# A change to a kernel

A Trainium2 kernel in raw Bass. Each change is traced through the code before it is run; then its result is given, and at the end why.

## The inputs

From the reference program:

~~~python
D_MODEL = 2048
BATCH = 1
SEQ = 256
DEPTH = 2
N_MIXERS = 4
DEEPNORM_ALPHA = (2.0 * DEPTH) ** 0.25
DEEPNORM_BETA = (8.0 * DEPTH) ** -0.25
LN_EPS = 1e-5
D_FF = 4 * D_MODEL
NEG_INF = -1e30
LRU_WIDTH = D_MODEL
LRU_BLOCKS = 8
LRU_BLOCK_W = LRU_WIDTH // LRU_BLOCKS
CONV_WIDTH = 4
LRU_C = 8.0
ATTN_HEAD_DIM = 128
ATTN_HEADS = D_MODEL // ATTN_HEAD_DIM
MOBA_BLOCK = 256
MOBA_TOPK = 3
MOBA_Q_CHUNK = 16
ROPE_THETA = 500000.0
ROPE_DIM = ATTN_HEAD_DIM // 4
RWKV_HEAD_DIM = 64
RWKV_HEADS = D_MODEL // RWKV_HEAD_DIM
RWKV_DECAY_LORA = 96
RWKV_AAA_LORA = 96
RWKV_GATE_LORA = 256
RWKV_LNX_EPS = 64e-5
POOL_WINDOWS = (2, 4, 8, 16)
POOL_GROUPS = len(POOL_WINDOWS)
POOL_GROUP_W = D_MODEL // POOL_GROUPS
kernel_name = "hybrid_rglru_moba_rwkv7_pool_deepnorm"
~~~

The reference program's inputs, by name, type and shape:

~~~text
x: float32 [1, 256, 2048]
ln_g: float32 [2, 2, 2048]
ln_b: float32 [2, 2, 2048]
mlp_w1: float32 [2, 2048, 8192]
mlp_w2: float32 [2, 8192, 2048]
rg_w_in: float32 [1, 2048, 4096]
rg_conv_w: float32 [1, 4, 2048]
rg_conv_b: float32 [1, 2048]
rg_gate_a_w: float32 [1, 8, 256, 256]
rg_gate_a_b: float32 [1, 8, 256]
rg_gate_x_w: float32 [1, 8, 256, 256]
rg_gate_x_b: float32 [1, 8, 256]
rg_lambda: float32 [1, 2048]
rg_w_out: float32 [1, 2048, 2048]
moba_w_qkv: float32 [1, 2048, 6144]
moba_w_out: float32 [1, 2048, 2048]
rwkv_mu: float32 [0, 6, 2048]
rwkv_w_rkv: float32 [0, 3, 2048, 2048]
rwkv_w0: float32 [0, 2048]
rwkv_w_w1: float32 [0, 2048, 96]
rwkv_w_w2: float32 [0, 96, 2048]
rwkv_a0: float32 [0, 2048]
rwkv_a_w1: float32 [0, 2048, 96]
rwkv_a_w2: float32 [0, 96, 2048]
rwkv_g_w1: float32 [0, 2048, 256]
rwkv_g_w2: float32 [0, 256, 2048]
rwkv_k_k: float32 [0, 2048]
rwkv_k_a: float32 [0, 2048]
rwkv_r_k: float32 [0, 32, 64]
rwkv_lnx_g: float32 [0, 2048]
rwkv_lnx_b: float32 [0, 2048]
rwkv_w_out: float32 [0, 2048, 2048]
pool_w: float32 [0, 4, 512, 512]
pool_scale: float32 [0, 2048]
~~~

## The kernel

This version passes the check below. Parts that the changes do not touch are left out, as marked.

~~~python
from contextlib import ExitStack
import numpy as np
import concourse.bass as bass
from concourse import mybir
F32 = mybir.dt.float32
F32R = mybir.dt.float32r
ALU = mybir.AluOpType
ACT = mybir.ActivationFunctionType
AX_X = mybir.AxisListType.X
P = 128
T = 256
D = 2048
NC = D // P
HALVES = T // P
GROUP = 4
NG = NC // GROUP
COLS = GROUP * P
KCH = 2
BLOCKS = NC // KCH
BLK = KCH * COLS
STAGE = 4
SPLITS = 8
AHEAD = 7
D_FF = 8192
SLABS = D_FF // D
# ... lines 26 to 33 left out
QK_SCALE = 128 ** -0.5
# ... lines 35 to 37 left out
B_G = B_GATES + BLOCKS
B_RO = B_G + NG * BLOCKS
B_MLP0 = B_RO + NG * BLOCKS
B_QKV = B_MLP0 + 2 * SLABS * NG * BLOCKS
B_MO = B_QKV + 3 * NG * BLOCKS
B_MLP1 = B_MO + NG * BLOCKS
B_END = B_MLP1 + 2 * SLABS * NG * BLOCKS
SLAB_BLOCKS = 2 * NG * BLOCKS
T_U, T_G, T_RO, T_MLP0, T_MO, T_MLP1 = 0, 4, 8, 12, 44, 48
R_X, R_CONV, R_RO, R_LN0, R_SQ0, R_LN1, R_ATT, R_LN2, R_SQ1 = 0, 8, 16, 24, 32, 64, 72, 80, 88
LATE = AHEAD + BLOCKS - 1
START = AHEAD + 2
NEXT = LATE + 3
STEPS = 2 * NG
# ... lines 52 to 57 stand in the diff
def build_trunk(nc, x, ln_g, ln_b, mlp_w1, mlp_w2, rg_w_in, rg_conv_w, rg_conv_b, rg_gate_a_w,
                rg_gate_a_b, rg_gate_x_w, rg_gate_x_b, rg_lambda, rg_w_out, moba_w_qkv, moba_w_out,
                rope, out):
    with ExitStack() as ctx:
        def sb(name, shape, dt=F32):
            return ctx.enter_context(nc.sbuf_tensor(name, shape, dt))
        def sem(name):
            return ctx.enter_context(nc.semaphore(name))
        xin = sb("xin", [P, NC, 2, T], F32R)
        hid = sb("hid", [P, NC, 2, T], F32R)
        gate = sb("gate", [P, NC * T])
        f1 = sb("f1", [P, NC * T])
        f2 = sb("f2", [P, NC * T])
        f3 = sb("f3", [P, NC * T])
        wst = sb("wst", [P, STAGE, BLK])
        wh = sb("wh", [P, SPLITS, BLK], F32R)
        wl = sb("wl", [P, SPLITS, BLK], F32R)
        prm = sb("prm", [P, 256])
        ident = sb("ident", [P, P])
        eps = sb("eps", [P, 1])
        ones = sb("ones", [P, P])
        maskt = sb("maskt", [P, 3 * P])
# ... lines 80 to 83 left out
        tok = sb("tok", [P, 3, HALVES])
        stat = sb("stat", [P, 4, 8])
        ps = ctx.enter_context(nc.psum_tensor("ps", [P, 8, 512], F32))
# ... lines 87 to 90 left out
        qg = f3[:, 0:1024].rearrange("p (c t) -> p c t", t=T)
        kg = f3[:, 1024:2048].rearrange("p (c t) -> p c t", t=T)
        vg = f3[:, 2048:3072].rearrange("p (a n) -> p a n", a=HALVES)
        rot = f3[:, 3072:4096].rearrange("p (c t) -> p c t", t=T)
        sqr = f2[:, 0:1024].rearrange("p (q n) -> p q n", q=GROUP)
# ... lines 96 to 102 stand in the diff
        diag = f2[:, 0:4 * P].rearrange("p (h k n) -> p h k n", h=HALVES, k=2)
        norm_t = f3[:, :].rearrange("p (c t) -> p c t", t=T)
        std, rstd, shift = tok[:, 0, :], tok[:, 1, :], tok[:, 2, :]
# ... lines 106 to 112 left out
        wl_done = sem("wl_done")
        mm_done = sem("mm_done")
        pair_ready = sem("pair_ready")
        psum_free = sem("psum_free")
# ... lines 117 to 126 left out
        hl_copied = sem("hl_copied")
# ... lines 128 to 142 left out
        prepped = sem("prepped")
# ... lines 144 to 153 left out
        ln_inv = sem("ln_inv")
        z_dve = sem("z_dve")
        z_pool = sem("z_pool")
# ... lines 157 to 162 stand in the diff
        att_link = sem("att_link")
        bias_ready = sem("bias_ready")
# ... lines 165 to 172 stand in the diff
        out_link = sem("out_link")
        q_ready = sem("q_ready")
        out_shift = sem("out_shift")
        diag_ready = sem("diag_ready")
        out_sum = sem("out_sum")
        out_act = sem("out_act")
        out_done = sem("out_done")
# ... lines 180 to 185 stand in the diff
            return ps[:, 4 + k % 4, :].rearrange("p (c t) -> p c t", t=T)
        def cols_of(w, first):
            return w.rearrange("(b k p) n -> b p k n", k=KCH, p=P)[:, :, :, bass.ds(first, COLS)]
        block = ctx.enter_context(nc.Block())
        @block.sync
        def _(sp):
            def load_block(src, kb, b):
                slot = kb % STAGE
                if b is not None:
                    sp.wait_ge(wl_done, b - (STAGE - 1))
                sp.dma_start(wst[:, slot, :].rearrange("p (k n) -> p k n", k=KCH), src)\
                  .then_inc(stage_full[slot], 16)
            def load_turn(w, col, b, also={}):
                col = sp.snap(col)
                src = cols_of(w, col)
                for kb in range(BLOCKS):
                    if kb in also:
                        also[kb]()
                    load_block(src[kb], kb, b + kb)
# ... lines 205 to 247 left out
            def load_mlp(layer, b0, sq0, free):
# ... lines 249 to 262 left out
                def load_w2_pair(s, b, also):
                    slab = sp.snap(s + 0)
                    for n, (t, kb) in enumerate(W2_ORDER):
                        if n in also:
                            also[n]()
                        src = w2[bass.ds(slab, 1), kb * KCH * P:(kb + 1) * KCH * P, t * COLS:(t + 1) * COLS]
                        load_block(src.rearrange("s (k p) n -> p (s k) n", p=P), n, b + n)
                with sp.Fori(0, SLABS) as s:
# ... lines 271 to 274 left out
                    for t in range(2, NG):
                        load_turn(mlp_w1[layer], s * D + t * COLS, b0 + s * SLAB_BLOCKS + t * BLOCKS, squares(t - 2))
                    bw = b0 + NG * BLOCKS + s * SLAB_BLOCKS
                    load_w2_pair(s, bw, {**squares(2), **{BLOCKS + n: f for n, f in squares(3).items()}})
                    with sp.Fori(2, NG) as t:
# ... lines 280 to 291 stand in the diff
                for g in range(1, NG):
                    sp.wait_ge(out_done, h * (NG - 1) + g)
                    cols = slice(g * COLS, (g + 1) * COLS)
                    sp.dma_start(out[0, h * P:(h + 1) * P, cols], res[:, h, cols]).then_inc(stored, 16)
            sp.wait_ge(stored, 16 * HALVES * NG)
        @block.gpsimd
        def _(pool):
            pool.memset(ident[:, :], 0.0).then_inc(consts, 1)
            pool.memset(ones[:, :], 1.0 / D).then_inc(consts, 1)
            pool.memset(maskt[:, :], 0.0).then_inc(consts, 1)
# ... lines 302 to 315 left out
        def _(pe):
            one_by_one = [(n, low) for n in range(GROUP) for low in range(2)]
            by_twos = [(n, low) for m in range(0, GROUP, 2) for low in range(2) for n in (m, m + 1)]
            def turn(src, half, b, ready, between={}, halved=False):
                dst = banks(half)
                for kb in range(BLOCKS):
                    if kb in between:
                        between[kb]()
                    pe.wait_ge(pair_ready, ready + (kb + 1))
                    if halved and kb == 0:
                        pe.wait_ge(first_lo, 1)
                    else:
                        pe.wait_ge(wl_done, b + kb + 1)
                    for c in range(kb * KCH, (kb + 1) * KCH):
                        if halved and c == 1:
                            pe.wait_ge(wl_done, 1)
                        s = c // KCH % SPLITS
                        for n, low in (by_twos if kb == 0 else one_by_one):
                            w = slice(c % KCH * COLS + n * P, c % KCH * COLS + (n + 1) * P)
                            if low:
                                mm = pe.matmul(dst[:, n, 0:T], wl[:, s, w], src[:, c, 0, :],
                                               start=False, stop=(c == NC - 1))
# ... lines 338 to 357 stand in the diff
                    for kb in range(BLOCKS):
                        if a == 0:
                            pe.wait_ge(pair_ready, ready + (kb + 1))
# ... lines 361 to 367 stand in the diff
                                norm_unit(n, 0, kb - 3)
                    if a == 0:
                        mm.then_inc(ln_half, 1)
            def pair(src, b, ready, free):
                for j in range(2):
                    pe.wait_ge(psum_free, free + (j - 1))
                    turn(src, j, b + j * BLOCKS, ready)
            def input_pair(k):
                pe.wait_ge(x_loaded[k], 16)
                if k >= 4:
                    pe.wait_ge(pair_ready, R_X + k - 3)
# ... lines 379 to 403 left out
            for gt in range(4):
# ... lines 405 to 409 left out
                for half in range(2):
# ... lines 411 to 414 left out
                    for nl in range(2):
                        n = (gt // 2) * 4 + half * 2 + nl
                        for vc in range(2):
                            o = half * 4 + nl * 2 + vc
                            o_ap = dst[:, o // 2, (o % 2) * T:(o % 2 + 1) * T]
                            for kk in range(2):
# ... lines 421 to 424 left out
                                mm = pe.matmul(o_ap, wl[:, s, w], hid[:, c, 0, :], start=False,
                                               stop=(kk == 1))
                    mm.then_inc(mm_done, 1)
            pe.wait_ge(sig_done, 3)
            with pe.Fori(0, NG // 2) as h:
                for j in range(2):
                    if j == 1:
                        pe.wait_ge(sig_done, 4)
                    pe.wait_ge(psum_free, h * 2 + (T_G + j - 1))
                    turn(xin, j, B_G + h * (2 * BLOCKS) + j * BLOCKS, R_X)
# ... lines 435 to 441 stand in the diff
                    if g < 2:
                        pe.wait_ge(z_dve, Z_DVE * n + g + 1)
# ... lines 444 to 450 left out
                        pe.wait_ge(v_done, STEPS * n + g + 1)
                for q in range(GROUP):
# ... lines 453 to 496 stand in the diff
                        pe.wait_ge(h0_ready, NG * n + kb // 2 + 1)
                    pe.wait_ge(pair_ready, ready + (kb + 1))
                    pe.wait_ge(wl_done, b + kb + 1)
                    for c in range(kb * KCH, (kb + 1) * KCH):
                        for part, low in ((0, 0), (1, 0), (0, 1)):
                            for a in range(HALVES):
# ... lines 503 to 508 stand in the diff
                pe.wait_ge(q_ready, 1)
                for h in range(HALVES):
                    pe.matmul(ps[:, h, :], ident[:, :], bias_row[:, 0:COLS], start=True, stop=False)
# ... lines 512 to 516 left out
            def last_pair(b, ready, free, n):
                pe.wait_ge(psum_free, free - 1)
                token_turn(hid, 0, b, ready)
                pe.wait_ge(psum_free, free)
                last_token_turn(b + BLOCKS, ready, n)
                if n == 3:
# ... lines 523 to 548 stand in the diff
                               ready_h + s * (2 * NG), free + NG + s * (2 * NG) + 2)
                def w1(s):
                    with pe.Fori(0, NG // 2) as h:
# ... lines 552 to 558 left out
                out = b0 + NG * BLOCKS + s * SLAB_BLOCKS
                free_out = free + NG + s * 2 * NG
                w2_pair(s)
# ... lines 562 to 614 stand in the diff
        def _(act):
            def split_hi(b, turn_no, off):
                slot = off % STAGE
                act.wait_ge(stage_full[slot], turn_no * (16 * BLOCKS // STAGE) + 16 * (off // STAGE + 1))
                if not (isinstance(b, int) and b + off < SPLITS):
                    act.wait_ge(mm_done, b + (off - (SPLITS - 1)))
                act.activation(wh[:, off % SPLITS, :], wst[:, slot, :], ACT.Copy).then_inc(wh_done, 1)
            def splits(b, turn_no, lo=AHEAD, hi=AHEAD + BLOCKS):
                for off in range(lo, hi):
                    split_hi(b, turn_no, off)
            def take_hl(half, b, dst, done):
                act.wait_ge(mm_done, b + BLOCKS)
                act.activation(dst, banks(half)[:, :, T:2 * T], ACT.Copy).then_inc(done, 1)
            first = cols_of(rg_w_in[0], D)
# ... lines 629 to 732 left out
            def last_pair(b, no, n):
# ... lines 734 to 750 left out
                if n == 3:
                    output_half(1)
                    for h in range(HALVES):
                        act.wait_ge(out_sum, h + 1)
                        act.activation(res[:, h, 0:COLS], ps[:, h, :], ACT.Copy).then_inc(out_act, 1)
                        act.wait_ge(out_act, h + 1)
                        act.dma_start(out[0, h * P:(h + 1) * P, 0:COLS], res[:, h, 0:COLS]).then_inc(stored, 16)
                    return
                norm_value(n, 0, 3)
                for g in range(NG):
                    norm_value(n, 1, g)
# ... lines 762 to 770 stand in the diff
                    act.wait_ge(sq_turned, sq + s * NG + t + 1)
                    act.activation(hid[:, t * GROUP:(t + 1) * GROUP, 0, :], sq_t, ACT.Copy).then_inc(sq_hi, 1)
                def w1_turns(s):
                    for t in range(NG):
                        b, no = b0 + s * SLAB_BLOCKS + t * BLOCKS, b0 // BLOCKS + s * (2 * NG) + t
# ... lines 776 to 779 left out
                        act.wait_ge(mm_done, b + BLOCKS)
                        if t:
                            act.wait_ge(sq_turned, sq + s * NG + t)
                        for a in range(HALVES):
                            by_part = sqr.rearrange("p q (c a r) -> p a c q r", c=GROUP, a=HALVES)[:, a]
# ... lines 785 to 798 left out
                if n == 3:
                    act.wait_ge(prepped, NG * (n + 1))
                    for dst, src in ((gain_row, ln_g), (bias_row, ln_b)):
                        act.dma_start(dst, src[1, 1:2, :].to_broadcast([P, D])).then_inc(rows_loaded, 16)
                w1_turns(s)
                w2_turns(s, 2)
                out = b0 + NG * BLOCKS + s * SLAB_BLOCKS + 2 * BLOCKS
# ... lines 806 to 840 stand in the diff
        def _(dve):
            def split_lo(b, off):
                dve.wait_ge(wh_done, b + (off + 1))
                if not (isinstance(b, int) and b + off < SPLITS):
                    dve.wait_ge(mm_done, b + (off - (SPLITS - 1)))
                dve.tensor_tensor(wl[:, off % SPLITS, :], wst[:, off % STAGE, :], wh[:, off % SPLITS, :],
                                  ALU.subtract).then_inc(wl_done, 1)
            def splits(b, lo=AHEAD, hi=AHEAD + BLOCKS):
                for off in range(lo, hi):
                    split_lo(b, off)
            def add_hh(half, dst, copied, n):
                dve.wait_ge(copied, n)
                return dve.tensor_tensor(dst, dst, banks(half)[:, :, 0:T], ALU.add)
# ... lines 854 to 982 left out
            def cols_for(g):
                return slice(g * COLS, (g + 1) * COLS)
            def prepare(n, g):
                if n < 0:
                    dve.wait_ge(x_again[g], 16)
                    dve.tensor_scalar(res[:, :, cols_for(g)], res[:, :, cols_for(g)], ALPHA, None, ALU.mult)\
                       .then_inc(prepped, 1)
                else:
                    dve.wait_ge(rows_loaded, 32 * (n + 1))
                    dve.wait_ge(xt_done, STEPS * (n + 2))
                    dve.scalar_tensor_tensor(
                        out=res[:, :, cols_for(g)], in0=res[:, :, cols_for(g)], scalar=ALPHA,
                        in1=gain_row[:, cols_for(g)].unsqueeze(1).to_broadcast([P, HALVES, COLS]),
                        op0=ALU.mult, op1=ALU.mult).then_inc(res_link, 1)
                    dve.wait_ge(res_link, NG * n + g + 1)
                    dve.scalar_tensor_tensor(
                        out=res[:, :, cols_for(g)],
                        in0=bias_row[:, cols_for(g)].unsqueeze(1).to_broadcast([P, HALVES, COLS]), scalar=ALPHA,
                        in1=res[:, :, cols_for(g)], op0=ALU.mult, op1=ALU.add).then_inc(prepped, 1)
            def add_turn(half, b, cols):
                dve.wait_ge(mm_done, b + BLOCKS)
                dve.tensor_tensor(res[:, :, cols], res[:, :, cols], banks(half)[:, 0:HALVES, :], ALU.add)\
                   .then_inc(psum_free, 1)
            def statistics(g, free):
                dve.wait_ge(psum_free, free)
                for h in range(HALVES):
                    dve.bn_stats(bnst[:, h, g, :], res[:, h, cols_for(g)]).then_inc(ln_stat, 1)
            def last_turn(b, free, n):
# ... lines 1011 to 1083 left out
                splits(b, BLOCKS + 4, BLOCKS + 5)
                split_norm(1, 2)
                splits(b, BLOCKS + 5, BLOCKS + 6)
# ... lines 1087 to 1095 stand in the diff
                        last_turn(b, free + t, n)
                        return
                    splits(b, START, LATE)
                    dve.wait_ge(prepped, NG * n + t + 1)
# ... lines 1100 to 1102 left out
            def mlp(b0, sq, free, n):
# ... lines 1104 to 1155 left out
                for t in range(NG):
# ... lines 1157 to 1168 left out
                    if n == 3 and t == 0:
                        dve.wait_ge(rows_loaded, 32 * 4)
                        dve.wait_ge(ln_stat, 8 * n + HALVES)
                        dve.tensor_tensor(res[:, :, cols_for(0)], res[:, :, cols_for(0)],
                                          gain_row[:, cols_for(0)].unsqueeze(1).to_broadcast([P, HALVES, COLS]),
                                          ALU.mult).then_inc(q_ready, 1)
            out_unit(B_RO, T_RO, 0)
            mlp(B_MLP0, 0, T_MLP0, 1)
            cos_t = ropet[:, 0:1, :].to_broadcast([32, GROUP, T])
# ... lines 1178 to 1233 stand in the diff
        "rg_gate_a_b", "rg_gate_x_w", "rg_gate_x_b", "rg_lambda", "rg_w_out", "moba_w_qkv", "moba_w_out"]
def rope_table():
    inv = np.float32(500000.0) ** (-np.arange(0, 32, 2, dtype=np.float32) / np.float32(32))
# ... lines 1237 to 1255 left out
~~~

## The check

Each version is built for the chip and then run in the instruction-level simulator with its race detector on. The run must end, and the outputs must be finite and agree with the reference within bounds. A version can fail by a data race, a semaphore race, a deadlock, NaN or inf, wrong values, a read of memory that it has not written, or a refusal by the build. The simulator fills memory that was never written with NaN and refuses most reads of bytes that still belong to an earlier tile. The race detector takes semaphore waits and drains, with what follows from them, as order. Queue order serves between TensorE's matmuls and transposes, except in the row-tile case below; on another engine it does not order a compute instruction's write after an earlier compute instruction's read, whatever the distance. It also counts as data races, when nothing orders them, two engines on one PSUM bank and 32-partition quadrant, reads included; two matmuls from different row tiles of one tiling mode into one bank and quadrant; and two Pool instructions in which different Q7 cores both read or both write the same 16 partitions, the cores being counted from each operand's start partition. A wait on an engine's compute instruction covers its earlier compute instructions. Most reads of SBUF or PSUM bytes last written under another tensor's name are refused, padding included.

## Change 1, to the kernel above

~~~diff
--- before.py
+++ after.py
@@ -52,6 +52,8 @@
 BEGUN = 6
 Z_DVE = NG + 2
 HELD = BLOCKS - KCH
+MOVES = 16 * GROUP * GROUP
+PV_AT = BLOCKS
 W2_ORDER = [(t, kb) for lo, hi in ((0, HELD), (HELD, BLOCKS)) for t in range(2) for kb in range(lo, hi)]
 W2_DONE = [W2_ORDER.index((t, BLOCKS - 1)) + 1 for t in range(2)]
 C_LNG, C_LNB, C_CONVW, C_CONVB, C_BA, C_BX, C_LAM = 0, 64, 128, 192, 208, 224, 240
@@ -96,7 +98,11 @@
         quad = f2[:, 1024:2048].rearrange("p (i n) -> p i n", i=GROUP)
         sq_t = f2[:, 2048:3072].rearrange("p (c t) -> p c t", t=T)
         cosd = f2[:, 3072:4096].rearrange("p (c t) -> p c t", t=T)
+        qk_out = f2[:, 0:1024].rearrange("p (q n) -> p q n", q=GROUP)
+        qk_quad = f3[:, 3072:4096].rearrange("p (i n) -> p i n", i=GROUP)
         prob = f2[:, 0:1536].rearrange("p (h n) -> p h n", n=3 * P)
+        prob_out = f2[:, 1536:3072].rearrange("p (q n) -> p q n", q=GROUP)
+        prob_quad = f2[:, 0:1536].rearrange("p (i n) -> p i n", i=GROUP)
         probt = f2[:, 1536:3072].rearrange("p (h n) -> p h n", n=3 * P)
         res = f1[:, :].rearrange("p (a n) -> p a n", a=HALVES)
         gain_row, bias_row = gate[:, 0:D], gate[:, D:2 * D]
@@ -157,6 +163,8 @@
         v_done = sem("v_done")
         x_hi = sem("x_hi")
         h0_ready = sem("h0_ready")
+        qk_evict = sem("qk_evict")
+        qk_moved = sem("qk_moved")
         qk_link = sem("qk_link")
         qk_ready = sem("qk_ready")
         scores_done = sem("scores_done")
@@ -165,8 +173,8 @@
         exp_done = sem("exp_done")
         p_ready = sem("p_ready")
         v_stored = sem("v_stored")
-        pt_done = sem("pt_done")
-        pt_copied = sem("pt_copied")
+        p_moved = sem("p_moved")
+        pt_ready = sem("pt_ready")
         pv_done = sem("pv_done")
         pv_hi = sem("pv_hi")
         rows_loaded = sem("rows_loaded")
@@ -180,6 +188,9 @@
         stored = sem("stored")
         by_quad = nc.dram_tensor("sq_by_quad", (P, HALVES * COLS), F32, kind="Internal").ap()
         to_quad = by_quad.rearrange("(q t) (i n) -> i t q n", q=GROUP, i=GROUP)
+        def part_moves(dst, src, of):
+            return [(dst[q * 32:(q + 1) * 32, i, :], src[i * 32:(i + 1) * 32, q, :])
+                    for i in of for q in range(GROUP)]
         def banks(half):
             return ps[:, 4 * half:4 * half + 4, :]
         def xt_bank(k):
@@ -280,12 +291,29 @@
                         load_w2(s, t, bw + t * BLOCKS)
             load_rows(0)
             load_mlp(0, B_MLP0, 0, T_MLP0)
-            with sp.Fori(0, NG) as g:
-                for part in range(3):
-                    load_turn(moba_w_qkv[0], part * D + g * COLS,
-                              B_QKV + (3 * g + part) * BLOCKS)
+            def move_qk(g, part):
+                sp.wait_ge(qk_evict, HALVES * (2 * g + part + 1))
+                if 2 * g + part:
+                    sp.wait_ge(qk_ready, 2 * g + part)
+                for dst, src in part_moves(qk_quad, qk_out, (0, 1)):
+                    sp.dma_start(dst, src).then_inc(qk_moved, 16)
+            def move_p(g):
+                sp.wait_ge(p_ready, g + 1)
+                for dst, src in part_moves(prob_quad, prob_out, (0, 1)):
+                    sp.dma_start(dst, src).then_inc(p_moved, 16)
+            for g in range(NG):
+                k_before = {2: lambda: move_qk(g - 1, 1)} if g else {}
+                p_before = {BLOCKS - 1: lambda: move_p(g - 1)} if g else {}
+                for part, also in enumerate((k_before, p_before, {2: lambda: move_qk(g, 0)})):
+                    load_turn(moba_w_qkv[0], part * D + g * COLS, B_QKV + (3 * g + part) * BLOCKS, also)
             load_rows(1)
-            with sp.Fori(0, NG) as t:
+            for n, (t, kb) in enumerate(W2_ORDER):
+                if n == 2:
+                    move_qk(NG - 1, 1)
+                if n == 2 * BLOCKS - 1:
+                    move_p(NG - 1)
+                load_block(cols_of(moba_w_out[0], t * COLS)[kb], n, B_MO + n)
+            with sp.Fori(2, NG) as t:
                 load_turn(moba_w_out[0], t * COLS, B_MO + t * BLOCKS)
             load_mlp(1, B_MLP1, SLABS * NG, T_MLP1)
             for h in range(HALVES):
@@ -338,20 +366,23 @@
                             else:
                                 pe.matmul(dst[:, n, :], wh[:, s, w], src[:, c, :, :], start=(c == 0), stop=False)
                     mm.then_inc(mm_done, 1)
-            def token_step(src, half, a, c, part, low, at=None):
+            def token_step(src, first, a, c, part, low, at=None):
                 s = (c // KCH if at is None else at) % SPLITS
                 w = slice(c % KCH * COLS, (c % KCH + 1) * COLS)
-                return pe.matmul(banks(half)[:, a, :], src[:, c, part, a * P:(a + 1) * P],
+                dst = ps[:, first + a, :]
+                return pe.matmul(dst, src[:, c, part, a * P:(a + 1) * P],
                                  (wl if low else wh)[:, s, w], start=(c == 0 and part + low == 0),
                                  stop=(c == NC - 1 and low == 1))
-            def token_turn(src, half, b, ready):
+            def token_turn(src, first, b, ready, between={}):
                 for kb in range(BLOCKS):
+                    if kb in between:
+                        between[kb]()
                     pe.wait_ge(pair_ready, ready + (kb + 1))
                     pe.wait_ge(wl_done, b + kb + 1)
                     for c in range(kb * KCH, (kb + 1) * KCH):
                         for part, low in ((0, 0), (1, 0), (0, 1)):
                             for a in range(HALVES):
-                                mm = token_step(src, half, a, c, part, low)
+                                mm = token_step(src, first, a, c, part, low)
                     mm.then_inc(mm_done, 1)
             def last_token_turn(b, ready, n):
                 for a in range(HALVES):
@@ -361,7 +392,7 @@
                             pe.wait_ge(wl_done, b + kb + 1)
                         for c in range(kb * KCH, (kb + 1) * KCH):
                             for part, low in ((0, 0), (1, 0), (0, 1)):
-                                mm = token_step(hid, 1, a, c, part, low)
+                                mm = token_step(hid, 4, a, c, part, low)
                         if a == 1:
                             mm.then_inc(mm_done, 1)
                             if n < 3 and 3 <= kb < 3 + NG:
@@ -435,7 +466,7 @@
             def token_pair(src, b, ready, free):
                 for j in range(2):
                     pe.wait_ge(psum_free, free + (j - 1))
-                    token_turn(src, j, b + j * BLOCKS, ready)
+                    token_turn(src, 4 * j, b + j * BLOCKS, ready)
             def norm_unit(n, h, g):
                 if h == 0:
                     bank = 6 + g % 2
@@ -453,44 +484,17 @@
                     c = g * GROUP + q
                     mm = pe.transpose(ps[:, bank, q * P:(q + 1) * P], res[:, h, c * P:(c + 1) * P], ident[:, :])
                 mm.then_inc(xt_done, 1)
-            def half_of(bank_row, h):
-                return bank_row.rearrange("p (k t) -> p k t", k=2)[:, :, h * P:(h + 1) * P]
             def begin_with_first_half(n, b, free):
                 pe.wait_ge(psum_free, free - 1)
                 for kb in range(BEGUN):
                     pe.wait_ge(h0_ready, NG * n + kb // 2 + 1)
                     pe.wait_ge(wh_done, b + kb + 1)
                     for c in range(kb * KCH, (kb + 1) * KCH):
-                        if n == 1:
-                            for m in range(GROUP):
-                                w = slice(c % KCH * COLS + m * P, c % KCH * COLS + (m + 1) * P)
-                                pe.matmul(half_of(ps[:, m, :], 0), wh[:, c // KCH % SPLITS, w], xin[:, c, :, 0:P],
-                                          start=(c == 0), stop=False)
-                        else:
-                            for part in range(2):
-                                token_step(xin, 0, 0, c, part, 0)
+                        for part in range(2):
+                            token_step(xin, 0, 0, c, part, 0)
                     if kb >= 3:
                         norm_unit(n, 1, kb - 3)
                 norm_unit(n, 1, 3)
-            def begun_turn(n, b, ready):
-                for kb in range(BLOCKS):
-                    if kb >= BEGUN:
-                        pe.wait_ge(h0_ready, NG * n + kb // 2 + 1)
-                    pe.wait_ge(pair_ready, ready + (kb + 1))
-                    pe.wait_ge(wl_done, b + kb + 1)
-                    for c in range(kb * KCH, (kb + 1) * KCH):
-                        s = c // KCH % SPLITS
-                        for m, low in (by_twos if kb == BEGUN else one_by_one):
-                            w = slice(c % KCH * COLS + m * P, c % KCH * COLS + (m + 1) * P)
-                            if low:
-                                mm = pe.matmul(ps[:, m, 0:T], wl[:, s, w], xin[:, c, 0, :],
-                                               start=False, stop=(c == NC - 1))
-                            elif kb < BEGUN:
-                                pe.matmul(half_of(ps[:, m, :], 1), wh[:, s, w], xin[:, c, :, P:T],
-                                          start=False, stop=False)
-                            else:
-                                pe.matmul(ps[:, m, :], wh[:, s, w], xin[:, c, :, :], start=False, stop=False)
-                    mm.then_inc(mm_done, 1)
             def begun_token_turn(n, b, ready):
                 for kb in range(BLOCKS):
                     if kb >= BEGUN:
@@ -503,6 +507,24 @@
                                 if a or low or kb >= BEGUN:
                                     mm = token_step(xin, 0, a, c, part, low)
                     mm.then_inc(mm_done, 1)
+            def scores(g):
+                S = banks(1)
+                pe.wait_ge(qk_ready, 2 * g + 2)
+                if g:
+                    pe.wait_ge(pair_ready, R_ATT + 2 * g)
+                for h in range(GROUP):
+                    pe.matmul(S[:, h, 0:P], qg[:, h, 0:P], kg[:, h, 0:P], start=True, stop=True)
+                    mm = pe.matmul(S[:, h, P:3 * P], qg[:, h, P:T], kg[:, h, :], start=True, stop=True)
+                mm.then_inc(scores_done, 1)
+            def weighted(g):
+                pe.wait_ge(pt_ready, g + 1)
+                pe.wait_ge(v_stored, g + 1)
+                for h in range(GROUP):
+                    o_ap = ps[:, 6 + h // 2, (h % 2) * T:(h % 2 + 1) * T]
+                    pe.matmul(o_ap, vg[:, 0, h * P:(h + 1) * P], probt[:, h, 0:2 * P], start=True, stop=False)
+                    mm = pe.matmul(o_ap[:, P:T], vg[:, 1, h * P:(h + 1) * P], probt[:, h, 2 * P:3 * P],
+                                   start=False, stop=True)
+                mm.then_inc(pv_done, 1)
             def output_sums(free):
                 pe.wait_ge(psum_free, free + 1)
                 pe.wait_ge(rows_loaded, 32 * 4)
@@ -523,26 +545,34 @@
                     output_sums(free)
                     return
                 begin_with_first_half(n, b + 2 * BLOCKS, free + 2)
+            def held_pair(src, b, ready, free, between={}):
+                for n, (t, kb) in enumerate(W2_ORDER):
+                    if n in between:
+                        between[n]()
+                    if kb == 0:
+                        pe.wait_ge(psum_free, free + t - 1)
+                    pe.wait_ge(pair_ready, ready + (kb + 1))
+                    pe.wait_ge(wl_done, b + n + 1)
+                    for c in range(kb * KCH, (kb + 1) * KCH):
+                        for part, low in ((0, 0), (1, 0), (0, 1)):
+                            for a in range(HALVES):
+                                mm = token_step(src, 4 * t, a, c, part, low, n)
+                    mm.then_inc(mm_done, 1)
             def out_unit(b, ready, free, n):
-                token_pair(hid, b, ready, free)
+                if n == 2:
+                    held_pair(hid, b, ready, free, {HELD: lambda: pe.wait_ge(bias_ready, NG),
+                                                     PV_AT: lambda: weighted(NG - 1)})
+                else:
+                    token_pair(hid, b, ready, free)
                 last_pair(b + 2 * BLOCKS, ready, free + 2, n)
             def mlp(b0, ready_x, ready_h, free, n):
                 begun_token_turn(n - 1, b0, ready_x)
                 pe.wait_ge(psum_free, free)
-                token_turn(xin, 1, b0 + BLOCKS, ready_x)
+                token_turn(xin, 4, b0 + BLOCKS, ready_x)
                 token_pair(xin, b0 + 2 * BLOCKS, ready_x, free + 2)
                 def w2_pair(s):
-                    b = b0 + NG * BLOCKS + s * SLAB_BLOCKS
-                    for n, (t, kb) in enumerate(W2_ORDER):
-                        if kb == 0:
-                            pe.wait_ge(psum_free, free + NG + s * (2 * NG) + t - 1)
-                        pe.wait_ge(pair_ready, ready_h + s * (2 * NG) + (kb + 1))
-                        pe.wait_ge(wl_done, b + n + 1)
-                        for c in range(kb * KCH, (kb + 1) * KCH):
-                            for part, low in ((0, 0), (1, 0), (0, 1)):
-                                for a in range(HALVES):
-                                    mm = token_step(hid, t, a, c, part, low, n)
-                        mm.then_inc(mm_done, 1)
+                    held_pair(hid, b0 + NG * BLOCKS + s * SLAB_BLOCKS, ready_h + s * (2 * NG),
+                              free + NG + s * (2 * NG))
                 def w2(s):
                     w2_pair(s)
                     token_pair(hid, b0 + NG * BLOCKS + s * SLAB_BLOCKS + 2 * BLOCKS,
@@ -562,53 +592,18 @@
                 last_pair(out + 2 * BLOCKS, ready_h + s * (2 * NG), free_out + 2, n)
             out_unit(B_RO, R_RO, T_RO, 0)
             mlp(B_MLP0, R_LN0, R_SQ0, T_MLP0, 1)
-            for it in range(NG // 2):
-                for j in range(2):
-                    g = it * 2 + j
-                    X, Y = banks(j), banks(1 - j)
-                    b = B_QKV + it * (6 * BLOCKS) + j * (3 * BLOCKS)
-                    if g == 0:
-                        begun_turn(1, b, R_LN1)
-                    else:
-                        turn(xin, j, b, R_LN1)
-                    pe.wait_ge(pair_ready, it * 4 + (2 * j + R_ATT))
-                    turn(xin, 1 - j, b + BLOCKS, R_LN1)
-                    pe.wait_ge(qk_ready, it * 4 + 2 * j + 1)
-                    for kb in range(BLOCKS):
-                        if kb == BLOCKS // 2:
-                            pe.wait_ge(qk_ready, it * 4 + 2 * j + 2)
-                            for h in range(GROUP):
-                                pe.matmul(Y[:, h, 0:P], qg[:, h, 0:P], kg[:, h, 0:P], start=True, stop=True)
-                                mm = pe.matmul(Y[:, h, P:3 * P], qg[:, h, P:T], kg[:, h, :],
-                                               start=True, stop=True)
-                            mm.then_inc(scores_done, 1)
-                        pe.wait_ge(wl_done, b + 2 * BLOCKS + kb + 1)
-                        s = kb % SPLITS
-                        for kk in range(KCH):
-                            c = kb * KCH + kk
-                            w = slice(kk * COLS, (kk + 1) * COLS)
-                            for a in range(HALVES):
-                                tok = slice(a * P, (a + 1) * P)
-                                pe.matmul(X[:, a, :], xin[:, c, 0, tok], wh[:, s, w], start=(c == 0), stop=False)
-                                pe.matmul(X[:, a, :], xin[:, c, 1, tok], wh[:, s, w], start=False, stop=False)
-                                mm = pe.matmul(X[:, a, :], xin[:, c, 0, tok], wl[:, s, w], start=False,
-                                               stop=(c == NC - 1))
-                        mm.then_inc(mm_done, 1)
-                    pe.wait_ge(p_ready, g + 1)
-                    for h in range(GROUP):
-                        for k in range(3):
-                            mm = pe.transpose(Y[:, h, k * P:(k + 1) * P], prob[:, h, k * P:(k + 1) * P],
-                                              ident[:, :])
-                        mm.then_inc(pt_done, 1)
-                    pe.wait_ge(v_stored, g + 1)
-                    for h in range(GROUP):
-                        pe.wait_ge(pt_copied, it * (2 * GROUP) + j * GROUP + h + 1)
-                        o_ap = X[:, 2 + h // 2, (h % 2) * T:(h % 2 + 1) * T]
-                        pe.matmul(o_ap, vg[:, 0, h * P:(h + 1) * P], probt[:, h, 0:2 * P],
-                                  start=True, stop=False)
-                        mm = pe.matmul(o_ap[:, P:T], vg[:, 1, h * P:(h + 1) * P], probt[:, h, 2 * P:3 * P],
-                                       start=False, stop=True)
-                    mm.then_inc(pv_done, 1)
+            for g in range(NG):
+                b = B_QKV + 3 * g * BLOCKS
+                own, other = 2 * (g % 2), 2 * (1 - g % 2)
+                if g == 0:
+                    begun_token_turn(1, b, R_LN1)
+                else:
+                    pe.wait_ge(qk_evict, HALVES * 2 * g)
+                    token_turn(xin, own, b, R_LN1)
+                    pe.wait_ge(v_stored, g)
+                token_turn(xin, other, b + BLOCKS, R_LN1, {1: lambda: weighted(g - 1)} if g else {})
+                pe.wait_ge(qk_evict, HALVES * (2 * g + 1))
+                token_turn(xin, own, b + 2 * BLOCKS, R_LN1, {BLOCKS - 1: lambda: scores(g)})
             out_unit(B_MO, R_ATT, T_MO, 2)
             mlp(B_MLP1, R_LN2, R_SQ1, T_MLP1, 3)
         @block.scalar
@@ -762,9 +757,18 @@
                     if g >= 1:
                         splits(b, no, BLOCKS + 5 + g, BLOCKS + 6 + g)
             def out_unit(b0, n):
-                act.activation(tok[:, 1, 0:1], eps[:, 0:1], ACT.Sqrt)
-                for j in range(2):
-                    splits(b0 + j * BLOCKS, b0 // BLOCKS + j, START, NEXT)
+                if n == 0:
+                    act.activation(tok[:, 1, 0:1], eps[:, 0:1], ACT.Sqrt)
+                    splits(b0, b0 // BLOCKS, START, NEXT)
+                else:
+                    exponentials(NG - 1)
+                    splits(b0, b0 // BLOCKS, START, START + 2)
+                    move_p(NG - 1)
+                    splits(b0, b0 // BLOCKS, START + 2, LATE + 2)
+                    weighted_hi(NG - 1)
+                    act.activation(tok[:, 1, 0:1], eps[:, 0:1], ACT.Sqrt)
+                    splits(b0, b0 // BLOCKS, LATE + 2, NEXT)
+                splits(b0 + BLOCKS, b0 // BLOCKS + 1, START, NEXT)
                 last_pair(b0 + 2 * BLOCKS, b0 // BLOCKS + 2, n)
             def mlp(b0, sq, n):
                 def squares_hi(s, t):
@@ -806,35 +810,59 @@
                 last_pair(out, out // BLOCKS, n)
             out_unit(B_RO, 0)
             mlp(B_MLP0, 0, 1)
-            with act.Fori(0, NG // 2) as it:
-                for j in range(2):
-                    g = it * 2 + j
-                    b = B_QKV + it * (6 * BLOCKS) + j * (3 * BLOCKS)
-                    no = B_QKV // BLOCKS + it * 6 + j * 3
-                    for part, dst in enumerate((qg, kg)):
-                        splits(b + part * BLOCKS, no + part, START, LATE)
-                        take_hl((j, 1 - j)[part], b + part * BLOCKS, dst, hl_copied)
-                        splits(b + part * BLOCKS, no + part, LATE, NEXT)
-                    bv, nv = b + 2 * BLOCKS, no + 2
-                    splits(bv, nv, START, AHEAD + 4)
-                    act.wait_ge(bias_ready, g + 1)
-                    for h in range(GROUP):
-                        for a, cols in enumerate((slice(0, P), slice(P, 3 * P))):
-                            ex = act.activation(prob[:, h, cols], prob[:, h, cols], ACT.Exp, scale=QK_SCALE,
-                                                bias=stat[:, h, 2 + a:3 + a], accum_out=stat[:, h, 4 + a:5 + a])
-                    ex.then_inc(exp_done, 1)
-                    splits(bv, nv, AHEAD + 4, LATE)
-                    act.wait_ge(mm_done, bv + BLOCKS)
-                    act.activation(vg, banks(j)[:, 0:2, :], ACT.Copy).then_inc(v_stored, 1)
-                    for h in range(GROUP):
-                        act.wait_ge(pt_done, it * (2 * GROUP) + j * GROUP + h + 1)
-                        act.activation(probt[:, h, :], banks(1 - j)[:, h, 0:3 * P], ACT.Copy)\
-                           .then_inc(pt_copied, 1)
-                    act.wait_ge(pv_done, g + 1)
-                    act.activation(hid[:, bass.ds(g * GROUP, GROUP), 0, :],
-                                   banks(j)[:, 2:4, :].rearrange("p b (c t) -> p (b c) t", t=T),
-                                   ACT.Copy).then_inc(pv_hi, 1)
-                    splits(bv, nv, LATE, NEXT)
+            def take_qk(g, part, first):
+                act.wait_ge(mm_done, B_QKV + (3 * g + part + 1) * BLOCKS)
+                if part == 0 and g:
+                    act.wait_ge(pt_ready, g)
+                if part:
+                    act.wait_ge(qk_moved, MOVES * (2 * g + 1))
+                for a in range(HALVES):
+                    by_part = qk_out.rearrange("p q (c a r) -> p a c q r", c=GROUP, a=HALVES)[:, a]
+                    by_col = ps[:, first + a, :].rearrange("p (c q r) -> p c q r", c=GROUP, q=GROUP)
+                    act.activation(by_part, by_col, ACT.Copy).then_inc(qk_evict, 1)
+                act.wait_ge(qk_evict, HALVES * (2 * g + part + 1))
+                if 2 * g + part:
+                    act.wait_ge(qk_ready, 2 * g + part)
+                for dst, src in part_moves(qk_quad, qk_out, (2, 3)):
+                    act.dma_start(dst, src).then_inc(qk_moved, 16)
+            def exponentials(g):
+                act.wait_ge(bias_ready, g + 1)
+                for h in range(GROUP):
+                    for a, cols in enumerate((slice(0, P), slice(P, 3 * P))):
+                        ex = act.activation(prob[:, h, cols], prob[:, h, cols], ACT.Exp, scale=QK_SCALE,
+                                            bias=stat[:, h, 2 + a:3 + a], accum_out=stat[:, h, 4 + a:5 + a])
+                ex.then_inc(exp_done, 1)
+            def move_p(g):
+                act.wait_ge(p_ready, g + 1)
+                for dst, src in part_moves(prob_quad, prob_out, (2, 3)):
+                    act.dma_start(dst, src).then_inc(p_moved, 16)
+            def weighted_hi(g):
+                act.wait_ge(pv_done, g + 1)
+                act.activation(hid[:, g * GROUP:(g + 1) * GROUP, 0, :],
+                               ps[:, 6:8, :].rearrange("p b (c t) -> p (b c) t", t=T), ACT.Copy).then_inc(pv_hi, 1)
+            for g in range(NG):
+                b, no = B_QKV + 3 * g * BLOCKS, B_QKV // BLOCKS + 3 * g
+                own, other = 2 * (g % 2), 2 * (1 - g % 2)
+                if g:
+                    exponentials(g - 1)
+                splits(b, no, START, START + 2)
+                if g:
+                    move_p(g - 1)
+                splits(b, no, START + 2, LATE + 1)
+                take_qk(g, 0, own)
+                splits(b, no, LATE + 1, NEXT)
+                b, no = b + BLOCKS, no + 1
+                splits(b, no, START, START + 1)
+                if g:
+                    weighted_hi(g - 1)
+                splits(b, no, START + 1, LATE + 1)
+                take_qk(g, 1, other)
+                splits(b, no, LATE + 1, NEXT)
+                b, no = b + BLOCKS, no + 1
+                splits(b, no, START, LATE + 1)
+                act.wait_ge(mm_done, b + BLOCKS)
+                act.activation(vg, ps[:, own:own + 2, :], ACT.Copy).then_inc(v_stored, 1)
+                splits(b, no, LATE + 1, NEXT)
             out_unit(B_MO, 2)
             mlp(B_MLP1, SLABS * NG, 3)
         @block.vector
@@ -1087,9 +1115,52 @@
                 split_norm(0, 3)
                 split_norm(1, 3)
                 splits(b, BLOCKS + 6, BLOCKS + 9)
+            def softmax_end(g):
+                dve.wait_ge(exp_done, g + 1)
+                dve.reciprocal(stat[:, :, 6:8], stat[:, :, 4:6]).then_inc(att_link, 1)
+                dve.wait_ge(att_link, 3 * g + 3)
+                by_part = prob_out.rearrange("p q (h k r) -> p k h q r", k=3, r=32)
+                for k in range(3):
+                    a = min(k, 1)
+                    ins = dve.tensor_tensor(by_part[:, k],
+                                            prob[:, :, k * P:(k + 1) * P].rearrange("p h (q r) -> p h q r", r=32),
+                                            stat[:, :, 6 + a:7 + a].unsqueeze(2).to_broadcast([P, GROUP, GROUP, 32]),
+                                            ALU.mult)
+                ins.then_inc(p_ready, 1)
+            def turn_p(g):
+                dve.wait_ge(p_moved, MOVES * (g + 1))
+                dve.transpose(f2[:, 1536:3072].rearrange("p (b i t) -> p i b t", i=GROUP, t=32),
+                              prob_quad.rearrange("p i (b r) -> p i b r", r=32)).then_inc(pt_ready, 1)
+            def weighted_lo(g):
+                rows = slice(g * GROUP, (g + 1) * GROUP)
+                dve.wait_ge(pv_hi, g + 1)
+                dve.tensor_tensor(hid[:, rows, 1, :], ps[:, 6:8, :].rearrange("p b (c t) -> p (b c) t", t=T),
+                                  hid[:, rows, 0, :], ALU.subtract).then_inc(pair_ready, 2)
             def out_unit(b0, free, n):
+                held = (W2_DONE[0] - BLOCKS) if n == 2 else 0
                 for t in range(NG):
                     b = b0 + t * BLOCKS
+                    if n == 2 and t == 0:
+                        splits(b, START, START + 2)
+                        softmax_end(NG - 1)
+                        prepare(n - 1, t)
+                        splits(b, START + 2, LATE)
+                        turn_p(NG - 1)
+                        splits(b, LATE, LATE + 2)
+                        weighted_lo(NG - 1)
+                        splits(b, LATE + 2, LATE + held)
+                        dve.wait_ge(prepped, NG * n + t + 1)
+                        add_turn(0, b + held, cols_for(t))
+                        statistics(t, free + t + 1)
+                        continue
+                    if n == 2 and t == 1:
+                        prepare(n - 1, t)
+                        splits(b, LATE + held - BLOCKS, LATE)
+                        dve.wait_ge(prepped, NG * n + t + 1)
+                        add_turn(1, b, cols_for(t))
+                        splits(b, LATE, NEXT)
+                        statistics(t, free + t + 1)
+                        continue
                     prepare(n - 1, t)
                     if t == NG - 1:
                         dve.wait_ge(prepped, NG * n + t + 1)
@@ -1178,56 +1249,55 @@
             sin_t = ropet[:, 1:2, :].to_broadcast([32, GROUP, T])
             swap = [k ^ ROPE_HALF for k in range(32)]
             dve.wait_ge(consts, 6)
-            with dve.Fori(0, NG // 2) as it:
-                for j in range(2):
-                    g = it * 2 + j
-                    b = B_QKV + it * (6 * BLOCKS) + j * (3 * BLOCKS)
-                    for part, dst in enumerate((qg, kg)):
-                        splits(b + part * BLOCKS, START, LATE)
-                        links = it * 12 + 6 * j + 3 * part
-                        n = it * 4 + 2 * j + part
-                        add_hh((j, 1 - j)[part], dst, hl_copied, T_RO + n + 1).then_inc(qk_link, 1)
-                        dve.wait_ge(qk_link, links + 1)
-                        dve.tensor_tensor(cosd[0:32, :, :], dst[0:32, :, :], cos_t, ALU.mult)
-                        dve.stream_shuffle(rot[0:32, :, :], dst[0:32, :, :], swap).then_inc(qk_link, 1)
-                        dve.wait_ge(qk_link, links + 2)
-                        dve.tensor_tensor(rot[0:32, :, :], rot[0:32, :, :], sin_t, ALU.mult)\
-                           .then_inc(qk_link, 1)
-                        dve.wait_ge(qk_link, links + 3)
-                        splits(b + part * BLOCKS, LATE, LATE + 1)
-                        dve.tensor_tensor(dst[0:32, :, :], cosd[0:32, :, :], rot[0:32, :, :], ALU.add)\
-                           .then_inc(qk_ready, 1)
-                        splits(b + part * BLOCKS, LATE + 1, NEXT)
-                    bv = b + 2 * BLOCKS
-                    al = it * 6 + 3 * j
-                    splits(bv, START, AHEAD + 3)
-                    dve.wait_ge(scores_done, g + 1)
-                    dve.tensor_tensor(prob, banks(1 - j)[:, :, 0:3 * P],
-                                      maskt[:, :].unsqueeze(1).to_broadcast([P, GROUP, 3 * P]), ALU.add)\
-                       .then_inc(att_link, 1)
-                    dve.wait_ge(att_link, al + 1)
-                    dve.tensor_reduce(stat[:, :, 0:1], prob[:, :, 0:P], AX_X, ALU.max)
-                    dve.tensor_reduce(stat[:, :, 1:2], prob[:, :, P:3 * P], AX_X, ALU.max)\
-                       .then_inc(att_link, 1)
-                    dve.wait_ge(att_link, al + 2)
-                    dve.tensor_scalar(stat[:, :, 2:4], stat[:, :, 0:2], -QK_SCALE, None, ALU.mult)\
-                       .then_inc(bias_ready, 1)
-                    splits(bv, AHEAD + 3, AHEAD + 4)
-                    dve.wait_ge(exp_done, g + 1)
-                    dve.reciprocal(stat[:, :, 6:8], stat[:, :, 4:6]).then_inc(att_link, 1)
-                    dve.wait_ge(att_link, al + 3)
-                    dve.tensor_tensor(prob[:, :, 0:P], prob[:, :, 0:P],
-                                      stat[:, :, 6:7].to_broadcast([P, GROUP, P]), ALU.mult)
-                    dve.tensor_tensor(prob[:, :, P:3 * P], prob[:, :, P:3 * P],
-                                      stat[:, :, 7:8].to_broadcast([P, GROUP, 2 * P]), ALU.mult)\
-                       .then_inc(p_ready, 1)
-                    splits(bv, AHEAD + 4, LATE)
-                    dve.wait_ge(pv_hi, g + 1)
-                    rows = bass.ds(g * GROUP, GROUP)
-                    dve.tensor_tensor(hid[:, rows, 1, :],
-                                      banks(j)[:, 2:4, :].rearrange("p b (c t) -> p (b c) t", t=T),
-                                      hid[:, rows, 0, :], ALU.subtract).then_inc(pair_ready, 2)
-                    splits(bv, LATE, NEXT)
+            def rotate(g, part, dst):
+                links = 3 * (2 * g + part)
+                dve.wait_ge(qk_moved, MOVES * (2 * g + part + 1))
+                dve.transpose(dst.rearrange("p c (a i t) -> p i (c a) t", a=HALVES, t=32),
+                              qk_quad.rearrange("p i (b r) -> p i b r", r=32)).then_inc(qk_link, 1)
+                dve.wait_ge(qk_link, links + 1)
+                dve.tensor_tensor(cosd[0:32, :, :], dst[0:32, :, :], cos_t, ALU.mult)
+                dve.stream_shuffle(rot[0:32, :, :], dst[0:32, :, :], swap).then_inc(qk_link, 1)
+                dve.wait_ge(qk_link, links + 2)
+                dve.tensor_tensor(rot[0:32, :, :], rot[0:32, :, :], sin_t, ALU.mult).then_inc(qk_link, 1)
+            def rotated(g, part, dst):
+                dve.wait_ge(qk_link, 3 * (2 * g + part) + 3)
+                dve.tensor_tensor(dst[0:32, :, :], cosd[0:32, :, :], rot[0:32, :, :], ALU.add).then_inc(qk_ready, 1)
+            for g in range(NG):
+                b = B_QKV + 3 * g * BLOCKS
+                if g:
+                    splits(b, START, START + 2)
+                    softmax_end(g - 1)
+                    splits(b, START + 2, LATE)
+                    turn_p(g - 1)
+                    splits(b, LATE, NEXT)
+                else:
+                    splits(b, START, NEXT)
+                b += BLOCKS
+                splits(b, START, START + 2)
+                if g:
+                    weighted_lo(g - 1)
+                rotate(g, 0, qg)
+                splits(b, START + 2, START + 3)
+                rotated(g, 0, qg)
+                splits(b, START + 3, NEXT)
+                b += BLOCKS
+                splits(b, START, START + 2)
+                rotate(g, 1, kg)
+                splits(b, START + 2, START + 3)
+                rotated(g, 1, kg)
+                splits(b, START + 3, LATE + 1)
+                dve.wait_ge(scores_done, g + 1)
+                dve.tensor_tensor(prob, banks(1)[:, :, 0:3 * P],
+                                  maskt[:, :].unsqueeze(1).to_broadcast([P, GROUP, 3 * P]), ALU.add)\
+                   .then_inc(att_link, 1)
+                dve.wait_ge(att_link, 3 * g + 1)
+                dve.tensor_reduce(stat[:, :, 0:1], prob[:, :, 0:P], AX_X, ALU.max)
+                dve.tensor_reduce(stat[:, :, 1:2], prob[:, :, P:3 * P], AX_X, ALU.max)\
+                   .then_inc(att_link, 1)
+                dve.wait_ge(att_link, 3 * g + 2)
+                dve.tensor_scalar(stat[:, :, 2:4], stat[:, :, 0:2], -QK_SCALE, None, ALU.mult)\
+                   .then_inc(bias_ready, 1)
+                splits(b, LATE + 1, NEXT)
             out_unit(B_MO, T_MO, 2)
             mlp(B_MLP1, SLABS * NG, T_MLP1, 3)
 _INS = ["x", "ln_g", "ln_b", "mlp_w1", "mlp_w2", "rg_w_in", "rg_conv_w", "rg_conv_b", "rg_gate_a_w",
~~~

### Trace

1. The diff, in order.
 - Constants: `MOVES = 16*GROUP*GROUP` = 256, `PV_AT` = 8.
 - Views: `qk_out` f2[0:1024], `qk_quad` f3[3072:4096] (aliases `rot`), `prob_out` f2[1536:3072] (aliases `probt`), `prob_quad` f2[0:1536] (aliases `prob`).
 - Semaphores: `qk_evict`, `qk_moved`, `p_moved`, `pt_ready` added; `pt_done`, `pt_copied` removed.
 - Sync: the QKV loop is unrolled, with `move_qk`/`move_p`; the first two w_out turns run in `W2_ORDER`.
 - Tensor: `token_step` takes a bank; `scores`, `weighted`, `held_pair`; Q, K and V become token-major.
 - Scalar: `take_qk`, `exponentials`, `move_p`, `weighted_hi`.
 - Vector: `softmax_end`, `turn_p`, `weighted_lo`, `rotate`, `rotated`.

2. Move counts. `part_moves(…, (0,1))` gives 2*4 = 8 DMAs on Sync and 8 on Scalar, 16 each: 256 per (g, part), which is `MOVES`. `rotate` waits `MOVES*(2g+part+1)`. Can increments of a later round meet an earlier wait? `move_qk` number k = 2g+part waits `qk_ready` k, set by `rotated` of k-1, after the wait on `MOVES*k`. So rounds do not overlap. `p_moved`: round g+1 needs `p_ready` g+2, from the vector after `turn_p(g)` waited. This closes.

3. Layout of Q/K. The token turn puts tokens a*128+p on partitions and 512 columns (c q r) in bank first+a. `by_part` for a is p c q r of qk_out[p, q, (c a r)]. `qk_quad[q*32+r', i, n] = qk_out[i*32+r', q, n]`: partition q*32+t holds token i*32+t, feature quad q, n = (c,a,r). The 32x32 transpose per block (i, b=(c a)) on quadrant q: output partition q*32+r, free t. Output `p i (c a) t` at column c*256+a*128+i*32+t. Feature c*128+q*32+r is on partition q*32+r, token a*128+i*32+t. Correct.
 `dst.rearrange("p c (a i t) -> p i (c a) t")`: is (c a) mergeable? c stride 256, count 4; a stride 128, count 2: merges to stride 128, count 8. Fine: 4-dimensional with partitions. `by_part` after indexing a: p, c, q, r — strides c 64 (a·r), q 256, r 1; four dims. Input by_col: also p, c, q, r. Legal.

4. Layout of P. `prob_out` p q (h k r): 4*3*32 = 384 per q, 1536 total. `prob_quad` [p, i, 384]; after the move partition q*32+t' holds query i*32+t', column quad q, (h k r). The transpose output is f2[1536:3072] as (b i t): column b*128+i*32+t with b = h*3+k; partition q*32+r = key within the block. `probt[:, h, k*128+query]` matches. k=0 is query half 0 × keys 0–127; k=1,2 are query half 1 × keys 0–127 and 128–255. `weighted` uses probt[0:2P] with vg[:,0] and [2P:3P] with vg[:,1] onto o_ap[P:T]. Correct.
 `softmax_end`: `by_part[:, k]` is p h q r; the input is p h q r; stat slice [P,4,1].unsqueeze(2) → [P,4,1,1] broadcast. k=0 uses 6, others 7. Fine.

5. f2 overlaps: `qk_out` [0:1024], `prob` [0:1536], `cosd` [3072:4096], `probt`/`prob_out` [1536:3072]. Scalar `take_qk(g,0)` writes qk_out, killing prob_quad(g-1): it waits `pt_ready` g. Good. `take_qk(g,1)` waits `qk_moved` MOVES*(2g+1), so part 0's reads are over. The vector's `prob` write at scores(g): qk_out part 1 moves are done, as `rotate(g,1)` waited for them all. `move_p(g)` writes `prob_quad` over `prob` after `p_ready`, whose increment follows the three multiplies in vector order; a wait on an instruction covers earlier ones. `softmax_end(g)` writes prob_out over probt(g-1): reads by `weighted(g-1)`; the vector waited `pv_hi` in `weighted_lo(g-1)`. `turn_p(g)` writes probt over prob_out: DMA reads done by p_moved. At g=0, qk_out sits over `sqr` from mlp; earlier readers finish well before the xin of R_LN1, reached through the DMA and last-pair chain. `diag` f2[0:512] belongs to the output sums at n == 3, after all of this.

6. f3: `qk_quad`/`rot` with `norm_t` f3 all. Round 0 `move_qk` waits only `qk_evict` 2. norm_t reads produce xin, which PE read before mm_done of the Q turn; `pair_ready` R_LN1 counts cover it. Round k waits `qk_ready` k, after rot read. Within `rotate`, stream_shuffle writes rot[0:32] over qk_quad, which the transpose read on the same engine: `qk_link` links+1 waited. Good. cosd write in round k+1 against the read by `rotated` k: `rotate` waits qk_moved, whose move waited qk_ready. qg overwritten by `rotate(g,0)`: scores(g-1) done since the vector waited scores_done. vg overwritten by scalar at g: weighted(g-1) via pv_done. The last f3 use, prepare/norm at n=2, follows weighted(3).

7. PSUM. g=0: own=0, other=2. Q banks 0,1; K 2,3; V 0,1; scores 4–7 at kb 7 of V; weighted(0) in 6,7 during K of g=1. g=1: own=2, Q in 2,3: K(0) evicted? `qk_evict >= 4` before. Good. K(1) banks 0,1: `v_stored` 1. Good. V(1) banks 2,3: `qk_evict` 2*3 = 6. weighted(0) in 6,7: scores(0) banks read by the vector add; pt_ready follows it. scores(1) waits `pair_ready` R_ATT+2, after weighted_lo. scores(0) in banks 4–7: earlier users there were the mlp last pair's norm units in banks 4 to 7 and the last token turn 4,5; begun_token_turn waits h0_ready and pair_ready for R_LN1, which follow those reads. Q(0) in banks 0,1 waits psum_free in `begin_with_first_half`; K(0) in banks 2,3: earlier readers in norm? `xt_bank` uses 4+k%4, and `diag`/shift use is omitted; xin full implies done.
 V-turn at g=0 is Q's bank: waits `qk_evict` 2. Good.

8. out_unit n=2. held_pair: n=0, t=0 waits `psum_free` T_MO-1 = 43; t=0 writes banks 0,1. Last QKV g=3: own=2, other=0; V(3) in 2,3, K(3) in 0,1. K(3) evicted: scores(3) waited qk_ready 8. Good. t=1 at n=6 writes banks 4,5: `HELD` wait `bias_ready` NG closes the scores read (the add precedes it). weighted(3) at n=8 in banks 6,7. hid pair_ready: R_ATT + kb+1; kb=6 needs R_ATT+7, i.e. weighted_lo(3), after n=8. W2_ORDER: t0 kb0-5, t1 kb0-5, t0 kb6,7 (n 12,13), t1 kb6,7. Fine. Does psum_free still reach T_MO? The old pass added nothing in QKV either, given T_MO=44=T_MLP0+32.

9. Deadlock check of weighted(3) at n=8: needs pt_ready 4, from the vector's turn_p after splits(b, START+2, LATE). START=9, LATE=14: `split_lo` off 13 needs mm_done b+6. PE has n=0..7 done before weighted: mm_done b+8. Good. Then splits LATE,16: mm_done b+8. Good: off 15 needs b+8. weighted_lo, then off 16 onward needs b+9. Scalar: splits START+2..LATE+2 = 11..15, off 15 needs b+8, then weighted_hi. Good. Sync: move_p at n=15: load n needs `wl_done` b+n-3; n=14 needs b+11, available after START+2=11 splits (off 9,10 are done → wl_done b+11). `softmax_end` then needs exp_done. Good. Scalar move_p at START+2 too: off 10 needs stage 10 and `mm_done` b+3.
 Vector splits off 11 need wh off 11, after scalar move_p, needing p_ready, ahead in the vector. Fine. Sync move_qk(3,1) at n=2 has qk_evict 8 needed.

10. Deadlock in the QKV loop. K(g) on Sync: move_p(g-1) at kb 7 of the K turn, loads at b+7 relative to K = off 15 relative to Q; load 14 needs wl_done off 11 count. Same as above. `move_qk(g,0)` at kb=2 of V: off 10 relative to K; vector rotates at START+2=11 after splits 9,10. Load off 9 done before; load off 10 comes after move_qk! Vector `split_lo` off 10 needs wh off 10, needs stage load off 10 (V kb 2), issued after `move_qk(g,0)` has waited `qk_evict`. The question is whether that wait needs load 10. `take_qk(g,0)` needs `mm_done` at the end of Q, scalar splits through offset 14 of Q, which is K block 6, and for g ≥ 1 `pt_ready` g. This closes without load 10. `move_qk(g,1)` also waits `qk_ready` 2g+1, from `rotated(g,0)` after split offset 11 of K = V block 3, loaded earlier. Closed.

11. K turn of g≥1. PE runs kb 0, then `weighted(g-1)`, whose `pt_ready` comes in the vector's Q phase after offset 13 (`mm_done` Q+6). Both splits of K offset 9 need `mm_done` K+2, which follows `weighted`; then `weighted_hi`, then `weighted_lo`. No cycle. Scores at V kb 7: `qk_ready` 2g+2 precedes vector offset 11 of V, and the vector's `scores_done` wait follows offset 14, needing only V+7.

12. Same-engine hazards on Vector. stat[6:8] is rewritten by the reciprocal of g; readers at g-1 are covered by `p_ready` → moves → `p_moved`. The `prob` add overwrites what `turn_p(g-1)` read: `pt_ready` → `take_qk` → `qk_evict` → `qk_moved` → vector. Closed by waits.

13. t=0/1 at n=2: `held` = 14-8 = 6; splits 16..19, add at `mm_done` b+14; t=1 splits 12,13 over b+8 = 20,21, then `mm_done` b0+16, then 22..24. Contiguous; the scalar side runs 16, then 17..24. Agrees.

14. Build points: `load_turn` now gives `sp.snap` a Python int; whether earlier callers do so is in lines left out. The DMAs are SBUF to SBUF with partitions only in dim 0, as the Trainium skill's DMA page demands. Only ScalarE and VectorE read PSUM.

15. Forecast: no failing line was found. The riskiest new access is the DMA into `qk_quad` over `rot`, closed by `sp.wait_ge(qk_ready, 2 * g + part)` and its scalar twin. The remaining doubt is round 0 over older f2/f3 views and the integer `snap`, both hanging on unprinted lines. A pass is expected.

Verdict before the run: it passes the check (chance of passing: 75 in 100).

### Result

The version passed the check. It also gave the right result on a Trainium2 chip.

## Why change 1 passed

A near version failed with a data race:

~~~text
PsumBankConflict: PSUM bank conflict (core 0): PE WRITE(ps) and the earlier DVE READ(ps) both use PSUM bank 4, partitions 0-31, and nothing orders them: the earlier instruction is DVE instruction #809 and engine PE is only synchronized with DVE instructions through #808.
Prior Instruction I-14895 : DVE TensorTensor wait:S[scores_done]>=4 out=[dt.float32@f2_set:[[4096, 128], [1, 1536]]] in=[dt.float32@ps_set+2048:[[4096, 128], [512, 4], [1, 384]], dt.float32@maskt_set:[[384, 128], [0, 4], [1, 384]]] op=AluOpType.add  update:S[att_link]++1
[cut]
~~~

From that version to this one:

~~~diff
--- before.py
+++ after.py
@@ -561,5 +561,6 @@
             def out_unit(b, ready, free, n):
                 if n == 2:
-                    held_pair(hid, b, ready, free, {PV_AT: lambda: weighted(NG - 1)})
+                    held_pair(hid, b, ready, free, {HELD: lambda: pe.wait_ge(bias_ready, NG),
+                                                     PV_AT: lambda: weighted(NG - 1)})
                 else:
                     token_pair(hid, b, ready, free)
~~~

The tightest place is `held_pair`'s second turn. At n = 6 (`HELD`) it begins writing banks 4 and 5, while `scores(3)` left banks 4 to 7 for the vector engine's mask add, `dve.tensor_tensor(prob, banks(1)[:, :, 0:3 * P], ...)`. The version passes because `{HELD: lambda: pe.wait_ge(bias_ready, NG), ...}` runs before that write: the fourth `bias_ready` follows the fourth add in the vector's own chain.

The near version lacks exactly that wait. Its other waits at n = 6 do not cover the add: `wl_done` b+7 comes from the split at offset 14 of V (B_MO + 6), the last split before the add, since `splits(b, START + 3, LATE + 1)` precedes `dve.wait_ge(scores_done, g + 1)`. The message agrees: PE is synchronized through #808, and the add waiting `scores_done>=4` is #809. One block later, `wl_done` b+8 would come from offset 15, after the add. `psum_free` 44 and `pair_ready` R_ATT+1 are older.

The rule is in the PSUM skill page and in the message: two engines on one bank and quadrant must be ordered, reads included. On the chip such an overlap raises a collision error; the near version there: not run.

The trace in hindsight. Step 8 decided it: "`HELD` wait `bias_ready` NG closes the scores read (the add precedes it)". These side remarks are false, though none changes the verdict. Step 9 says `move_qk(3,1)` needs `qk_evict` 8, but `HALVES * (2 * g + part + 1)` is 16. Step 11 says `qk_ready` 2g+2 precedes vector offset 11 of V, but `rotated(g, 1, kg)` comes after `splits(b, START + 2, START + 3)`, which is offset 11; that split needs only `mm_done` V+4, so no cycle arises. Step 6 counts `prepare` at n=2 as an f3 use after `weighted(3)`, but `prepare` touches `res` (f1) and the rows in `gate`, and its first call precedes `turn_p(NG - 1)`. Step 1 says V becomes token-major, but the removed code already computed V with `xin[:, c, 0, tok]` as the stationary operand; only Q and K change. The step did not count that `wl_done` b+7 stops one instruction short of the add, which makes that wait indispensable; step 15 named the DMA into `qk_quad` as riskiest instead. Steps 5, 6 and 7 rested on left-out norm and mlp lines for round 0, and step 14 on unseen callers of `snap` with a Python int. The pass settles those doubts for the build and simulator, and the right result on the chip agrees.

To carry over. When a change sends a matmul turn into banks that another engine still reads, count which instruction of that engine each existing wait reaches: a split-count wait may end exactly one instruction before the read.
